# A change to a kernel

A Trainium2 kernel in Tile. Each change is traced through the code before it is run; then its result is given, and at the end why.

## The inputs

From the reference program:

~~~python
D_MODEL = 1024
BATCH = 1
SEQ = 512
DEPTH = 2
N_MIXERS = 2
CHUNK = 64
A_HEADS = 8
A_DK = 128
A_DV = 128
A_CONV = 5
A_W = A_HEADS * A_DK
A_VW = A_HEADS * A_DV
A_CONV_CH = 2 * A_W + A_VW
A_IN = 2 * A_W + 2 * A_VW + 4 * A_HEADS
B_HEADS = 4
B_DK = 128
B_DV = 256
B_RANK = 16
B_TAU = 16.0
B_KW = B_HEADS * B_DK
B_VW = B_HEADS * B_DV
B_IN = 2 * B_KW + 2 * B_VW + 2 * B_RANK
D_FF = 4 * D_MODEL
DEEPNORM_ALPHA = (2 * DEPTH) ** 0.25
DEEPNORM_BETA = (8 * DEPTH) ** -0.25
LN_EPS = 1e-5
RMS_EPS = 1e-6
N_A_LAYERS = (DEPTH + 1) // 2
N_B_LAYERS = DEPTH // 2
kernel_name = "hybrid_gdn_gla_deepnorm_encoder"
F32 = jnp.float32
_drawn_inputs = setup_inputs
def setup_inputs(seed: int = 0) -> dict:
    key = jax.random.key(seed)
    ks = jax.random.split(key, 20)
    nrm = jax.random.normal
    x = nrm(ks[0], (BATCH, SEQ, D_MODEL), F32)
    a_w_in = nrm(ks[1], (N_A_LAYERS, D_MODEL, A_IN), F32) * D_MODEL ** -0.5
    a_conv = nrm(ks[2], (N_A_LAYERS, A_CONV, A_CONV_CH), F32) * A_CONV ** -0.5
    a_alog = jnp.log(jax.random.uniform(ks[3], (N_A_LAYERS, 2, A_HEADS), F32, 1.0, 16.0))
    dt = jnp.exp(jax.random.uniform(ks[4], (N_A_LAYERS, 2, A_HEADS), F32, math.log(1e-3), math.log(1e-1)))
    a_dt_bias = dt + jnp.log(-jnp.expm1(-dt))
    a_norm_g = 1.0 + 0.02 * nrm(ks[5], (N_A_LAYERS, A_DV), F32)
    a_w_out = nrm(ks[6], (N_A_LAYERS, A_VW, D_MODEL), F32) * (A_VW ** -0.5 * DEEPNORM_BETA)
    b_w_in = nrm(ks[7], (N_B_LAYERS, D_MODEL, B_IN), F32) * D_MODEL ** -0.5
    b_gate_w2 = nrm(ks[8], (N_B_LAYERS, 2, B_RANK, B_KW), F32) * B_RANK ** -0.5
    b_gate_b = 0.1 * nrm(ks[9], (N_B_LAYERS, 2, B_KW), F32)
    b_norm_g = 1.0 + 0.02 * nrm(ks[10], (N_B_LAYERS, B_DV), F32)
    b_w_out = nrm(ks[11], (N_B_LAYERS, B_VW, D_MODEL), F32) * (B_VW ** -0.5 * DEEPNORM_BETA)
    ln1_g = 1.0 + 0.02 * nrm(ks[12], (DEPTH, D_MODEL), F32)
    ln1_b = 0.02 * nrm(ks[13], (DEPTH, D_MODEL), F32)
    mlp_w1 = nrm(ks[14], (DEPTH, D_MODEL, D_FF), F32) * D_MODEL ** -0.5
    mlp_w2 = nrm(ks[15], (DEPTH, D_FF, D_MODEL), F32) * (D_FF ** -0.5 * DEEPNORM_BETA)
    ln2_g = 1.0 + 0.02 * nrm(ks[16], (DEPTH, D_MODEL), F32)
    ln2_b = 0.02 * nrm(ks[17], (DEPTH, D_MODEL), F32)
    return {"x": x, "a_w_in": a_w_in, "a_conv": a_conv, "a_alog": a_alog, "a_dt_bias": a_dt_bias,
            "a_norm_g": a_norm_g, "a_w_out": a_w_out, "b_w_in": b_w_in, "b_gate_w2": b_gate_w2,
            "b_gate_b": b_gate_b, "b_norm_g": b_norm_g, "b_w_out": b_w_out, "ln1_g": ln1_g,
            "ln1_b": ln1_b, "mlp_w1": mlp_w1, "mlp_w2": mlp_w2, "ln2_g": ln2_g, "ln2_b": ln2_b}
def setup_inputs(seed=0):
    import zlib
    import numpy as np
    out = dict(_drawn_inputs(seed))
    spreads = {}
    factors = {'a_norm_g': 8.0, 'b_gate_b': 6.308, 'b_norm_g': 8.0}
    for name, (base, spread) in spreads.items():
        noise = np.random.default_rng([zlib.crc32(name.encode()), seed]).standard_normal(out[name].shape)
        drawn = base * np.exp(spread * noise) if base else spread * noise
        out[name] = __import__('jax').numpy.asarray(drawn.astype(out[name].dtype))
    for name, factor in factors.items():
        out[name] = (out[name] * factor).astype(out[name].dtype)
    return out
~~~

## The kernel

This version passes the check below. Parts that the changes do not touch are left out, as marked.

~~~python
import contextlib
import math
import numpy as np
import concourse.bass as bass
from concourse import mybir
from concourse.masks import make_identity
F32 = mybir.dt.float32
F32R = mybir.dt.float32r
BF16 = mybir.dt.bfloat16
F16 = mybir.dt.float16
AF = mybir.ActivationFunctionType
ALU = mybir.AluOpType
AX = mybir.AxisListType
PSUM = bass.MemoryType.PSUM
P = 128
S = 512
D = 1024
KT = D // P
NT = S // P
# ... lines 20 to 23 left out
class Ctx:
    def __init__(self, tc, nc, pools):
        self.tc, self.nc = tc, nc
        self.const, self.big, self.wst, self.whl, self.small = pools
        nc_ = nc
        self.ident = self.const.tile([P, P], F32, name="ident")
        make_identity(nc_, self.ident[:, :])
        self.xth = self.xtl = self.xt = None
        self.cols = None
        self.dma_i = 0
        nc.scalar.preload_act_table_set("natural_log_exp_and_others")
    def dma(self, out, in_):
        self.dma_i += 1
        eng = self.nc.sync
        eng.dma_start(out, in_)
    def exp_ln_after(self, ins):
        with self.tc.issue_after(ins.ins):
            self.nc.scalar.preload_act_table_set("natural_log_exp_and_others")
# ... lines 42 to 47 left out
    def in_order(self, engine):
        traced = self.nc.cur_bb.bb.instructions
        last = traced[-1]
        yield
        start = next(k for k in reversed(range(len(traced))) if traced[k] is last) + 1
        prev = None
        for i in list(traced[start:]):
            if i.engine == engine:
                if prev is not None:
# ... lines 57 to 61 left out
    def banks(self, **bufs):
        with contextlib.ExitStack() as es:
            self.psum = {tag: es.enter_context(self.tc.tile_pool(name="ps" + tag, bufs=n, space=PSUM))
                         for tag, n in bufs.items()}
            yield
    def bank(self, shape, dt, name, tag):
        return self.psum[tag].tile(list(shape), dt, name=name, tag=tag)
    def split(self, src, shape, pool=None):
        nc = self.nc
        if pool is None:
            hi = self.whl.tile(shape, F32R, name="wh", tag="wh")
            lo = self.whl.tile(shape, F32R, name="wl", tag="wl")
        else:
            pool, hi, lo, bufs = pool
            hi = pool.tile(shape, F32R, name=hi, tag=hi, bufs=bufs)
            lo = pool.tile(shape, F32R, name=lo, tag=lo, bufs=bufs)
# ... lines 78 to 87 stand in the diff
        return self.split(st, [P, 2, 512], pool)
    def mm3(self, ps, ah, al, bh, bl, start, stop, stick=False, **kw):
        mm = self.nc.tensor.matmul
        mm(ps, ah, bh, start=start, stop=False, **kw)
        with self.tc.high_priority() if stick else contextlib.nullcontext():
            mm(ps, ah, bl, start=False, stop=False, **kw)
            mm(ps, al, bh, start=False, stop=stop, **kw)
    def stack(self, src, times):
        nc = self.nc
        n = src.shape[-1]
        both = self.whl.tile([P, KT, n * (times + 1)], F32R, name="ws", tag="wh")
        hi = both[:, :, :n * times]
        if times > 1:
            nc.scalar.copy(hi.rearrange("p k (i n) -> p k i n", n=n), src.unsqueeze(2).to_broadcast([P, KT, times, n]))
        else:
            nc.scalar.copy(hi, src)
        self.low = nc.vector.tensor_tensor(both[:, :, n * times:], src, both[:, :, :n].bitcast(F32), ALU.subtract)
        return both, n * times
    def stacked(self, ps, w, n, xh, xl, start, stop):
        mm = self.nc.tensor.matmul
        mm(ps[:w.shape[-1]], w, xh, start=start, stop=stop, skip_group_check=True)
        mm(ps[:n], w[:, :n], xl, start=False, stop=stop, skip_group_check=True)
    def proj_cm(self, w, c0, tag, n=P, name="pj", parts=None):
        wh, wl = parts or self.wcols(w, c0, n)
        ps = self.bank([P, S], F32, name=name, tag=tag)
        for k in range(KT):
            self.mm3(ps[:n, :], wh[:, k, :], wl[:, k, :], self.xth[:, k, :], self.xtl[:, k, :],
                     k == 0, k == KT - 1)
        return ps
    def proj_halves(self, specs, between=None):
        between = between or {}
        out = [self.bank([P, S], F32, name=name, tag=tag) for _, name, tag in specs]
        for hf in range(2):
            sl = slice(hf * 256, hf * 256 + 256)
# ... lines 122 to 131 left out
    def new_x(self):
        self.xth = self.big.tile([P, KT, S], F32R, name="xth", tag="xth")
        self.xtl = self.big.tile([P, KT, S], F32R, name="xtl", tag="xtl")
    def xpose(self, t, src, tags=("tp",), qs=(0, 1), warm=None):
        nc = self.nc
        for q in qs:
# ... lines 138 to 143 left out
            hi = self.xth[:, 4 * q:4 * q + 4, t * P:(t + 1) * P]
            lo = self.xtl[:, 4 * q:4 * q + 4, t * P:(t + 1) * P]
            if self.cols is not None:
                cols, room = self.cols
# ... lines 148 to 152 left out
            last = nc.scalar.copy(hi, ps)
            nc.vector.tensor_tensor(lo, ps, hi.bitcast(F32), ALU.subtract)
        return last
    def xposes(self, t, *tags):
        src = self.xt[t]
# ... lines 158 to 162 left out
    def whiten(self, xs):
        nc = self.nc
        st = self.small.tile([P, 2, 6], F32, name="bst", tag="bst1", bufs=3)
# ... lines 166 to 196 left out
    def load_ln(self, g, b, tile, after=None):
        out = []
        for i in range(4):
            t = tile(i)
            src = (g, b)[i // 2]
# ... lines 202 to 206 left out
    def layernorm(self, z, out, par, last=False, split=1):
        nc = self.nc
        w = 512 // split
        st = self.small.tile([P, 2 * split, 6], F32, name="bst", tag=f"bst{split}", bufs=(4, 3, 2)[split])
        mv = self.small.tile([P, 2], F32, name="bmv", tag="bmv")
        rstd = self.small.tile([P, 1], F32, name="rstd", tag="rstd")
        for i in range(2 * split):
            nc.vector.bn_stats(st[:, i, :], z[i // split][:, i % split * w:i % split * w + w])
        nc.vector.bn_aggr(mv, st)
        self.rsqrt(rstd, mv[:, 1:2], 1, 1.0, LN_EPS)
        for q in range(2):
            nc.vector.scalar_tensor_tensor(out[q], z[q], mv[:, 0:1], par[q], ALU.subtract, ALU.mult)
        for q in range(2):
            if last or q == 0:
                nc.vector.scalar_tensor_tensor(out[q], out[q], rstd[:, 0:1], par[2 + q], ALU.mult, ALU.add)
            else:
                nc.scalar.mul(out[q], out[q], rstd[:, 0:1])
# ... lines 224 to 228 left out
    def out_part(self, w, ks, lhs, z, tag, hf):
        nc = self.nc
        ws = [self.wrows(w, k * P, hf * 512) for k in ks[::2]]
        for t in range(NT):
            ps = self.bank([P, 512], F32, name="oa", tag=tag)
            sl = slice(t * P, (t + 1) * P)
            for i, k in enumerate(ks):
                ah, al = lhs(k, sl)
                wh, wl = ws[i // 2]
                self.mm3(ps, ah, al, wh[:, i % 2, :], wl[:, i % 2, :], i == 0, i == len(ks) - 1)
            nc.vector.scalar_tensor_tensor(z[t][hf], z[t][hf], ALPHA, ps, ALU.mult, ALU.add)
    def out_pieces(self, w, ks, lhs, z, tag, halves=(0, 1), piece=2):
# ... lines 241 to 247 stand in the diff
                    wh, wl = ws[i // 2]
                    self.mm3(ps, ah, al, wh[:, i % 2, :], wl[:, i % 2, :], i == 0, i == len(ks) - 1)
                    if i == len(ks) - 1:
                        self.nc.vector.scalar_tensor_tensor(z[t][hf], z[t][hf], ALPHA, ps, ALU.mult, ALU.add)
                    if i % piece == piece - 1:
                        yield 0.68 * piece, 0.0
    def out_last(self, w, ks, lhs, z, tags, par, homes=None, xtags=("tp",), late=0, room=None):
        nc = self.nc
        homes = iter(homes or [None] * len(ks))
        ws = [[self.wrows(w, k * P, hf * 512, next(homes)) for k in ks[::2]] for hf in range(2)]
        banks = {}
        self.cols = room and (par, room)
        def part(t, hf, js):
            sl = slice(t * P, (t + 1) * P)
            if (t, hf) not in banks:
                banks[t, hf] = self.bank([P, 512], F32, name="ob", tag=tags[(2 * t + hf) % len(tags)])
                if not room:
                    nc.tensor.matmul(banks[t, hf], self.ident, z[t][hf], start=True, stop=False)
            for i in js:
                ah, al = lhs(ks[i], sl)
                wh, wl = ws[hf][i // 2]
                self.mm3(banks[t, hf], ah, al, wh[:, i % 2, :], wl[:, i % 2, :], room is not None and i == 0, i == len(ks) - 1)
        n, m = len(ks), len(ks) // 2
        with self.in_order(mybir.EngineType.PE) if late else contextlib.nullcontext():
            if late:
                for t in range(2):
                    for hf in range(2):
                        part(t, hf, range(m))
            for t in range(NT):
                for hf in range(2):
                    part(t, hf, range(m if late and t < 2 else 0, n))
                    if hf == 0 and 0 < late <= t:
                        self.xpose(t - late, self.xt[t - late], xtags)
                    if room:
                        nc.vector.tensor_tensor(self.xh(t)[hf], z[t][hf], banks[t, hf], ALU.add)
                if room:
                    self.whiten(self.xh(t))
                else:
                    self.layernorm([banks[t, hf] for hf in range(2)], self.xh(t), par, last=late and t == NT - 1)
                if not late:
                    self.xpose(t, self.xt[t], xtags)
        return [t for t in range(NT - late, NT)]
def mlp(c, w1, w2, g, b, left, before=None, out=None):
    tc, nc = c.tc, c.nc
    V, A, T = nc.vector, nc.scalar, nc.tensor
    G = 4
    GF = FF // G // P
    HF = GF // 2
    HT = S // 2
    with c.banks(pj=2, X=2, Y=2, Z=2), tc.tile_pool(name="mlp", bufs=2) as pool:
# ... lines 298 to 309 left out
        def raw():
            return pool.tile([P, 2, 512], F32, name="w2r", tag="w2r", bufs=8)
        def load(gi, i, j, after=None):
            for q in range(2):
                load_part(gi, i, j, q, after)
        def load_part(gi, i, j, q, after=None):
# ... lines 316 to 324 left out
        def t_pair(i):
            return tuple(pool.tile([P, HF, HT], F32R, name=f"t{2 * i + j}", tag=f"t{2 * i + j}", bufs=1) for j in range(2))
        def x_block(i, j):
            return tuple(t[:, HF * j:HF * j + HF, HT * i:HT * i + HT] for t in (c.xth, c.xtl))
        def combos():
            f = lambda t: t.bitcast(F32)
            tmp = pool.tile([P, 2, HF, HT], F32, name="tx", tag="h", bufs=3)
            u, v = tmp[:, 0], tmp[:, 1]
            a12, a21, a22 = x_block(0, 1), x_block(1, 0), x_block(1, 1)
            op = {1: x_block(0, 0), 2: a12, 4: a22}
            def pair_of(i, src, dst):
                A.copy(dst[0], src)
                V.tensor_tensor(dst[1], src, f(dst[0]), ALU.subtract)
                op[i] = dst
            def diff(out, a, b):
                V.tensor_tensor(out, f(a[0]), f(b[0]), ALU.subtract)
                V.tensor_tensor(out, out, f(a[1]), ALU.add)
                V.tensor_tensor(out, out, f(b[1]), ALU.subtract)
            def neg(out, a, b):
                V.scalar_tensor_tensor(out, a, -1.0, f(b[0]), ALU.mult, ALU.subtract)
                V.tensor_tensor(out, out, f(b[1]), ALU.subtract)
            diff(v, a22, a21)
            yield op
            pair_of(5, v, t_pair(0))
            yield op
            diff(u, op[1], a21)
            yield op
            neg(v, u, a22)
            yield op
            pair_of(6, v, t_pair(1))
            yield op
            if before:
                for t in range(NT):
                    c.affine(t, lnp)
                    yield op
            neg(v, v, a12)
            yield op
            pair_of(3, v, t_pair(2))
            yield op
            while not_done:
                yield op
            pair_of(7, u, a21)
        def urgent():
            return tc.high_priority()
        def pairs(op, hs):
            raws, ws = {}, {}
# ... lines 371 to 374 left out
                    raws[n, i] = t = c.wst.tile([P, KT, P], F32, name="wst", tag="wst")
# ... lines 376 to 396 left out
            def bank():
                return c.bank([P, S], F32, name="pq", tag="pj")[:, :HT]
# ... lines 399 to 404 left out
            for n in range(N):
# ... lines 406 to 414 left out
                Z = bank()
# ... lines 416 to 447 left out
        def pair(src, where="ah"):
            return c.split(src, [P, HF, HT], pool=ring(where))
        def add(t, hf, ps, op=ALU.add, cs=slice(0, 512)):
# ... lines 451 to 477 left out
        def seconds(hs, tail):
# ... lines 479 to 489 left out
            def banks(tag):
                return [c.bank([P, 512], F32, name="p" + tag, tag=tag) for _ in range(2)]
# ... lines 492 to 503 left out
            for m, (gi, i) in enumerate(seq):
# ... lines 505 to 507 left out
                Z = None if m == 0 else Z
                if m == 1:
                    Z = banks("Z")
# ... lines 511 to 538 left out
        def last(gi, hs):
# ... lines 540 to 577 left out
            def part(ps, t, hf, ks, cs=slice(0, 512)):
                sl = slice(t % 2 * P, t % 2 * P + P)
                for k in ks:
                    wh, wl = ws[4 * hf + k // 2]
                    ah, al = a[t // 2, k // HF]
                    c.mm3(ps[:, cs], ah[:, k % HF, sl], al[:, k % HF, sl], wh[:, k % 2, cs], wl[:, k % 2, cs],
                          k == 0, k == GF - 1)
# ... lines 585 to 613 left out
        specs = [(c.wcols(w1, f * P, pool=ring("ah") if f == 3 else None), "pj", ("pj", "pj", "X", "X")[f]) for f in range(4)]
        if before:
            rows = iter(pool.tile([P, 4, 4, P], F32, name="yt", tag="h", bufs=3)[:, i] for i in range(4))
# ... lines 617 to 621 left out
        with c.in_order(mybir.EngineType.PE), c.in_order(mybir.EngineType.Pool):
            hs = {0: h}
# ... lines 624 to 669 left out
        for _ in range(n):
# ... lines 671 to 675 left out
def sel_masks(c, pool, tmp, mark):
# ... lines 677 to 679 left out
    for w in (1, 2, 4, 8, 16, 32, 64, 128):
        f = tmp().rearrange("p (a b) -> p a b", b=w)
        first = nc.gpsimd.memset(f, 1.0)
# ... lines 683 to 690 left out
        if w != 2:
# ... lines 692 to 694 left out
            else:
                nc.gpsimd.tensor_tensor(prev, fl, prev, ALU.subtract)
# ... lines 697 to 700 left out
B_H, B_DV = 4, 256
class GlaConst:
    def __init__(self, c, pool, gate_b, norm_g, cols, ln):
        self.pool = pool
        self.load = lambda: (c.ln_cols(cols, *ln), self.fetch(c, pool, gate_b, norm_g))
    def fetch(self, c, pool, gate_b, norm_g):
        nc = c.nc
        self.gb = pool.tile([P, 2, B_H], F32, name="gb", bufs=1)
        ins = nc.gpsimd.dma_start(self.gb, gate_b.rearrange("n (h p) -> p n h", p=P), allow_slow_non_contiguous=True)
        c.after(ins, c.low)
        self.ngb = pool.tile([P, 2, B_H], F32, name="ngb", bufs=1)
        nc.gpsimd.tensor_scalar(self.ngb, self.gb, -1.0, None, ALU.mult)
        self.gcol = pool.tile([P, B_DV // P], F32, name="gcol", bufs=1)
        ins = nc.gpsimd.dma_start(self.gcol, norm_g.rearrange("(i p) -> p i", p=P), allow_slow_non_contiguous=True)
        c.after(ins, c.low)
# ... lines 716 to 729 stand in the diff
        gl3 = pool.tile([P, S], F32R, name="gl3", tag="gl3", bufs=1)
        nc.scalar.copy(gl3, gps)
        nc.vector.tensor_tensor(gl3[low, :], gps[low, :], gl3[low, :].bitcast(F32), ALU.subtract)
        w2f = c.wst.tile([P, 2, S], F32, name="w2f", tag="wst")
        nc.gpsimd.memset(w2f, 0.0)
        for d in range(2):
            for i in range(4):
                r = 32 * i + 16 * d
                c.dma(w2f[r:r + 16, d, :], gate_w2[d])
        low = slice(32, 64)
        w23 = pool.tile([P, 2, S], F32R, name="w23", tag="w23", bufs=1)
# ... lines 741 to 769 stand in the diff
                        heads[h + 1].gates(s // 32)
                level = heads[h + 1].levels() if h + 1 < H else iter(())
                heads[h].states(behind, level)
                after = heads[h].norm
            behind(2)
# ... lines 775 to 787 stand in the diff
        c, h = self.c, self.h
        V, A = c.nc.vector, c.nc.scalar
        gl3, w23, gb, ngb, _ = self.consts
        if d == 0:
            self.F = self.pool.tile([P, 2, S], F32, name="F", tag="F", bufs=2)
        ps = c.bank([P, S], F32, name="lg", tag="tp")
        c.nc.tensor.matmul(ps, w23[:, d, h * P:(h + 1) * P], gl3, start=True, stop=True)
        e = self.t2("ge", 1)
        A.activation(e, ps, AF.Abs, bias=gb[:, d, h:h + 1])
        A.activation(e, e, AF.Exp, scale=-1.0)
        A.activation(e, e, AF.Ln, bias=1.0)
        r = self.t2("gr", 1)
        A.activation(r, ps, AF.Relu, bias=ngb[:, d, h:h + 1], scale=-1.0)
        V.tensor_tensor(r, r, e, ALU.add)
        A.activation(self.F[:, 1 - d, :], r, AF.Exp, scale=-1.0 / 16.0)
    def qk(self, ps=None):
        c, h = self.c, self.h
        A = c.nc.scalar
# ... lines 806 to 813 stand in the diff
                        if k == KT - 1:
                            self.keep(i, t, bk)
                        yield
            else:
                self.keep(i, t, ps[i])
    def keep(self, i, t, ps):
        if i == 0:
# ... lines 821 to 853 stand in the diff
        t2 = self.t2
        F = self.F
        self.E = E = pool.tile([P, 2, S], F32, name="E", tag="E", bufs=1)
        c.nc.gpsimd.memset(E, 1.0)
        self.sc = sc = pool.tile([P, NT, P], F32, name="sc", tag="sc", bufs=2)
        def blk(t, s):
            return t.rearrange("p (b two s) -> p b two s", two=2, s=s)
        def diag(t, s):
            a = t[:, 0, :]
            return bass.AP(a.tensor, a.offset, [list(a.ap[0]), [2 * s, S // (2 * s)], [S + s, 2], [1, s]])
        def score(kh, qh):
            ps = c.bank([P, NT, P], F32, name="scp", tag="ac")
            for n in range(NT):
                sl = slice(n * P, (n + 1) * P)
                T.matmul(ps[:, n, :], kh[:, sl], qh[:, sl], start=True, stop=True)
            return ps
        def bm(s):
            return self.masks[s].unsqueeze(1).to_broadcast([P, NT, P])
        k2 = t2("ge", 1)
        A.mul(k2, k, 2.0)
        s = 1
        while s < P:
            qh = t2("qh")
            V.tensor_tensor(blk(qh, s), blk(q, s), diag(F, s), ALU.mult)
# ... lines 878 to 882 left out
            nb = S // (2 * s)
            def bc(i, half, idx):
                return blk(F[:, i, :], s)[:, :, half, idx:idx + 1].to_broadcast([P, nb, s])
# ... lines 886 to 888 left out
            a = F[:, 0, :]
            x = bass.AP(a.tensor, a.offset + s, [list(a.ap[0]), [2 * s, nb], [S - 1, 2], [0, s]])
            V.tensor_tensor(diag(F, s), diag(F, s), x, ALU.mult)
            yield s
            ps = score(kh, qh)
            if s == 1:
                A.copy(sc, ps)
                V.copy_predicated(sc, bm(0), score(k2, q))
            else:
# ... lines 898 to 904 stand in the diff
        kd, qd = [], []
        for d in range(2):
            x = t2(("ge", "gr")[d], 1)
            V.tensor_tensor(x, k, E[:, d, :], ALU.mult)
            kd.append(x)
        for d in range(2):
            x = t2("qd")
            V.tensor_tensor(x, q, F[:, 1 - d, :], ALU.mult)
            qd.append(x)
        kt = []
        for d in range(2):
            behind(1)
            ps = c.bank([P, NT, P], F32, name="kdp", tag="tp")
            for n in range(NT):
                T.transpose(ps[:, n, :], kd[d][:, n * P:(n + 1) * P], c.ident)
            o = pool.tile([P, NT, P], F32, name=f"kdt{d}", tag=f"kdt{d}", bufs=1)
            A.copy(o, ps)
# ... lines 922 to 924 left out
        for i in range(NT - 1):
            for d in range(2):
                if i < 2 and d == 0:
                    behind(1)
                n = i if d == 0 else NT - 1 - i
                ps = c.bank([P, B_DV], F32, name="stp", tag=("ac", "tp")[d])
                T.matmul(ps, kt[d][:, n, :], v[:, n, :], start=True, stop=True)
                nw = pool.tile([P, B_DV], F32, name=f"st{d}", tag=f"st{d}", bufs=3)
                if cur[d] is None:
                    A.copy(nw, ps)
                else:
                    tot = F[:, 1, n * P + P - 1:n * P + P] if d == 0 else F[:, 0, n * P:n * P + 1]
                    V.scalar_tensor_tensor(nw, cur[d], tot, ps, ALU.mult, ALU.add)
                states[d][n + 1 - 2 * d] = cur[d] = nw
        self.ss = c.small.tile([P, NT], F32, name="ss", tag="ss")
        self.ob = {}
        for n in (1, 2, 0, 3):
            behind(1)
            if n != 1 and n != 3:
                next(level, None)
            sl = slice(n * P, (n + 1) * P)
            ops = c.bank([P, B_DV], F32, name="op", tag=("ac", "tp")[n % 2])
            mm = [(sc[:, n, :], v[:, n, :])] + [(qd[d][:, sl], states[d][n]) for d in range(2) if n in states[d]]
            for i, (l, r) in enumerate(mm):
# ... lines 949 to 956 stand in the diff
        V, A, T = c.nc.vector, c.nc.scalar, c.nc.tensor
        gcol = self.consts[-1]
# ... lines 959 to 971 stand in the diff
NEG = -1e30
class GdnConst:
    def __init__(self, c, pool, pz, w_in, a_log, dt_bias, conv_w, norm_g, behind):
        self.c, self.pool = c, pool
        nc = c.nc
        G, V = nc.gpsimd, nc.vector
        self.cum = [pool.tile([P, P], F32, name=f"cum{d}", tag="vn", bufs=9) for d in range(2)]
        self.ones = pool.tile([P, P], F32, name="ones", tag="vn", bufs=9)
        V.memset(self.ones, 1.0)
        self.pz = pz
        self.eps = pool.tile([P, 2], F32, name="eps", bufs=1)
        V.memset(self.eps[:, 0:1], 1e-6)
        V.memset(self.eps[:, 1:2], math.log(0.5 * P * RMS_EPS))
        self.ng = pool.tile([P, 1], F32, name="ng", bufs=1)
        self.cw = pool.tile([P, 5, 24], F32, name="cw", bufs=1)
        with c.in_order(mybir.EngineType.Pool):
            self.gates(w_in, a_log, dt_bias, conv_w, norm_g, behind)
            self.masks()
    def tri(self, t, d, strict, keep, drop):
        G = self.c.nc.gpsimd
        first = G.memset(t, keep)
        G.affine_select(out=t, in_=t, compare_op=ALU.is_gt if strict else ALU.is_ge, fill=drop, base=0,
                        pattern=[[1 - 2 * d, P]], channel_multiplier=2 * d - 1)
        return first
    def masks(self):
        c, pool = self.c, self.pool
        G = c.nc.gpsimd
        self.idb = pool.tile([P, P], BF16, name="idb", bufs=1)
        G.tensor_copy(self.idb, c.ident)
# ... lines 1001 to 1045 left out
    def gates(self, w_in, a_log, dt_bias, conv_w, norm_g, behind):
        c, pool = self.c, self.pool
        nc = c.nc
        G, V = nc.gpsimd, nc.vector
        M = 4 * A_H
# ... lines 1051 to 1056 left out
        st = c.wst.tile([P, KT, M], F32, name="bst", tag="wst")
# ... lines 1058 to 1063 left out
        G.dma_start(self.ng, norm_g.unsqueeze(1), allow_slow_non_contiguous=True)
        with c.tc.issue_after(behind.ins):
            ws = c.stack(st, 1)
# ... lines 1067 to 1104 left out
        self.last = V.tensor_tensor(y, y, bc(coef, M), ALU.mult)
# ... lines 1106 to 1111 left out
        self.gc = pool.tile([P, NT, 2, 8], F32, name="gc", bufs=1)
# ... lines 1113 to 1118 left out
def gdn(c, w_in, conv_w, a_log, dt_bias, norm_g, w_out, ln_g, ln_b, x, gc):
    tc, nc = c.tc, c.nc
    with c.banks(ch=2, pj=3, tp=1, ac=2), tc.tile_pool(name="gdn", bufs=1) as pool:
# ... lines 1122 to 1125 left out
        last = load_x(c, x, ("ac", "ch", "tp"), pz[64])
        g = GdnConst(c, pool, pz, w_in, a_log, dt_bias, conv_w, norm_g, last)
        hi = [c.big.tile([P, 2, S], F32R, name=f"oh{t}", tag=f"xt{t}") for t in range(NT)]
        lo = [pool.tile([P, S], F32R, name="ol", tag="ol", bufs=A_H) for h in range(A_H)]
        heads = [GdnHead(c, pool, g, h, w_in, hi[h // 2][:, h % 2, :], lo[h]) for h in range(A_H)]
        lhs = lambda k, sl: (hi[k // 2][:, k % 2, sl], lo[k][:, sl])
        z = [[None, None] for t in range(NT)]
        early = list(range(6))
# ... lines 1134 to 1147 left out
        T = 41
# ... lines 1149 to 1185 left out
class GdnHead:
    def __init__(self, c, pool, g, h, w_in, ohi, olo):
        self.c, self.pool, self.g, self.h, self.w_in, self.ohi, self.olo = c, pool, g, h, w_in, ohi, olo
    def t2(self, name, bufs, dt=F32):
# ... lines 1190 to 1192 left out
    def bank(self, name, dt=F32, shape=(P, NT, P), tag="ac"):
        return self.c.bank(shape, dt, name, tag)
# ... lines 1195 to 1199 left out
        V, A, g = self.c.nc.vector, self.c.nc.scalar, self.g
# ... lines 1201 to 1206 left out
    def project(self, done):
        c, pool, g, h = self.c, self.pool, self.g, self.h
        A = c.nc.scalar
# ... lines 1210 to 1237 left out
    def rows(self, done):
        c, pool, g, h = self.c, self.pool, self.g, self.h
        V, A, T = c.nc.vector, c.nc.scalar, c.nc.tensor
# ... lines 1241 to 1256 left out
        A.activation(lnr, ssp, AF.Ln, bias=g.eps[:, 0:1])
        rw = c.small.tile([P, NT, 2], F32, name="rw", tag="rw")
        c0 = c.small.tile([P, NT, 2], F32, name="c0", tag="c0")
        self.cj = cj = c.small.tile([P, NT, 2], F32, name="cj", tag="cj")
        gc, lnb = g.gc[:, :, :, h], g.lnb[:, :, :, h]
        lk = lnr[:, 0, :].unsqueeze(2).to_broadcast([P, NT, 2])
        V.scalar_tensor_tensor(rw, lk, -0.5, gc, ALU.mult, ALU.add)
        rs = c.small.tile([P, NT, 6], BF16, name="rsp", tag="rsp")
# ... lines 1265 to 1279 left out
        A.activation(self.heps, self.heps, AF.Exp, bias=g.eps[:, 1:2])
        self.ew = c.small.tile([P, NT, 2], F32, name="neg", tag="neg")
# ... lines 1282 to 1287 left out
    def solve(self, done):
        c, pool, g, h = self.c, self.pool, self.g, self.h
        V, A, T, G = c.nc.vector, c.nc.scalar, c.nc.tensor, c.nc.gpsimd
# ... lines 1291 to 1318 left out
        ex, at = [], [self.t2("on", 2), kks]
        for d, ps in enumerate(eps):
# ... lines 1321 to 1358 left out
        def both(m, s):
            v = m.rearrange("p n (b two s) -> p (n b) two s", two=2, s=s)
            a, b = v[:, :, 0, :], v[:, :, 1, :]
            layout = [list(q) for q in a.ap]
            return bass.AP(a.tensor, a.offset, layout[:1] + [[b.offset - a.offset, 2]] + layout[1:])
# ... lines 1364 to 1385 left out
        ps = prod(ath, dd, 64, 0)
# ... lines 1387 to 1389 left out
        ps = prod(xd, pd, 64, 0)
# ... lines 1391 to 1404 left out
        qk = self.bank("qk")
# ... lines 1406 to 1425 left out
        ps = self.bank("ktp", tag="tp")
# ... lines 1427 to 1432 left out
    def recur(self, done):
        c, pool, g, h = self.c, self.pool, self.g, self.h
        V, A, T = c.nc.vector, c.nc.scalar, c.nc.tensor
# ... lines 1436 to 1439 left out
        def both(make):
            for d in range(2):
                make(d)
# ... lines 1443 to 1501 left out
    def finish(self, done):
# ... lines 1503 to 1506 left out
        V, A, T = c.nc.vector, c.nc.scalar, c.nc.tensor
        ss = c.small.tile([P, NT], F32, name="oss", tag="ss")
# ... lines 1509 to 1513 left out
        on = self.t2("fo", 1)
        V.tensor_tensor(on, op, rs_.unsqueeze(2).to_broadcast([P, NT, P]), ALU.mult)
        yield 1.6, 6.0
        otp = self.bank("otp", tag="ch")
        for n in range(NT):
            T.transpose(otp[:, n, :], on[:, n, :], c.ident)
        p = pool.tile([P, S], F32, name="p", tag="fo", bufs=1)
        V.scalar_tensor_tensor(p, otp.rearrange("p n i -> p (n i)"), g.ng[:, 0:1], self.sz, ALU.mult, ALU.mult)
        A.copy(self.ohi, p)
        V.tensor_tensor(self.olo, p, self.ohi.bitcast(F32), ALU.subtract)
# ... lines 1524 to 1527 left out
def body(tc, nc, a, out):
    with contextlib.ExitStack() as es:
        def pool(name, bufs, **kw):
            return es.enter_context(tc.tile_pool(name=name, bufs=bufs, **kw))
        c = Ctx(tc, nc, (pool("const", 1), pool("big", 1), pool("wst", 3), pool("whl", 3), pool("small", 3)))
        x = a["x"][0]
        with tc.tile_pool(name="gcst", bufs=1) as gp:
            cols = c.const.tile([P, 2, KT], F32, name="cols")
            gc = GlaConst(c, gp, a["b_gate_b"][0], a["b_norm_g"][0], cols, (a["ln1_g"][1], a["ln1_b"][1]))
            left = gdn(c, a["a_w_in"][0], a["a_conv"][0], a["a_alog"][0], a["a_dt_bias"][0], a["a_norm_g"][0],
                       a["a_w_out"][0], a["ln1_g"][0], a["ln1_b"][0], x, gc)
            mlp(c, a["mlp_w1"][0], a["mlp_w2"][0], a["ln2_g"][0], a["ln2_b"][0], left)
            left = gla(c, gc, a["b_w_in"][0], a["b_gate_w2"][0], a["b_w_out"][0], cols)
        mlp(c, a["mlp_w1"][1], a["mlp_w2"][1], a["ln2_g"][1], a["ln2_b"][1], left,
            (a["ln1_g"][1], a["ln1_b"][1]), out=out[0])
def kernel(**inputs):
# ... lines 1544 to 1550 stand in the diff
        arrays[f"in_{name}"] = v
        aps[name] = nc.dram_tensor(f"in_{name}", v.shape, mybir.dt.from_np(v.dtype), kind="ExternalInput").ap()
    out = nc.dram_tensor("out_0", (1, S, D), F32, kind="ExternalOutput").ap()
    with tile.TileContext(nc) as tc:
        body(tc, nc, aps, out)
    r = run_bass_kernel_spmd(nc, [arrays], core_ids=[0])
    return r.results[0]["out_0"]
~~~

## The check

Each version is built for the chip and then run in the instruction-level simulator with its race detector on. The run must end, and the outputs must be finite and agree with the reference within bounds. A version can fail by a data race, a semaphore race, a deadlock, NaN or inf, wrong values, a read of memory that it has not written, or a refusal by the build. The simulator fills memory that was never written with NaN and refuses most reads of bytes that still belong to an earlier tile. Tile gives a tile its slot at its first write; tiles of one tag take their slots in the order in which the code first writes them, while other ready work may be reordered; a deadlock over slots is found when the kernel is built.

## Change 1, to the kernel above

~~~diff
--- before.py
+++ after.py
@@ -78,10 +78,18 @@
         nc.scalar.copy(hi, src)
         self.low = nc.vector.tensor_tensor(lo, src, hi.bitcast(F32), ALU.subtract)
         return hi, lo
-    def wcols(self, w, c0, n=P, pool=None):
+    def split_by_dma(self, src, shape):
+        nc = self.nc
+        hi = self.whl.tile(shape, F32R, name="wh", tag="wh")
+        lo = self.whl.tile(shape, F32R, name="wl", tag="wl")
+        nc.scalar.copy(hi, src)
+        nc.scalar.mul(lo, hi.bitcast(F32), -1.0)
+        nc.gpsimd.dma_start(lo, src, accum_op=ALU.add)
+        return hi, lo
+    def wcols(self, w, c0, n=P, pool=None, by_dma=False):
         st = self.wst.tile([P, KT, n], F32, name="wst", tag="wst")
         self.dma(st, w[:, c0:c0 + n].rearrange("(k p) n -> p k n", p=P))
-        return self.split(st, [P, KT, n], pool)
+        return self.split_by_dma(st, [P, KT, n]) if by_dma else self.split(st, [P, KT, n], pool)
     def wrows(self, w, r0, c0, pool=None):
         st = self.wst.tile([P, 2, 512], F32, name="wst", tag="wst")
         self.dma(st, w[r0:r0 + 2 * P, c0:c0 + 512].rearrange("(k p) n -> p k n", p=P))
@@ -241,7 +249,7 @@
         for hf in halves:
             ws = [self.wrows(w, k * P, hf * 512) for k in ks[::2]]
             for t in range(NT):
-                ps = self.bank([P, 512], F32, name="oa", tag=tag)
+                ps = self.bank([P, 512], F32, name="oa", tag=tag[t % len(tag)] if isinstance(tag, tuple) else tag)
                 sl = slice(t * P, (t + 1) * P)
                 for i, k in enumerate(ks):
                     ah, al = lhs(k, sl)
@@ -716,14 +724,18 @@
 def gla(c, gc, w_in, gate_w2, w_out, cols):
     tc, nc = c.tc, c.nc
     H = B_H
-    with c.banks(ac=2, tp=2, pj=4), tc.tile_pool(name="gla", bufs=2) as pool:
-        oth = pool.tile([P, KT, S], F32R, name="oth", tag="oth", bufs=1)
-        otl = pool.tile([P, KT, S], F32R, name="otl", tag="otl", bufs=1)
+    with c.banks(ac=2, tp=2, X=2, Y=2), tc.tile_pool(name="gla", bufs=2) as pool:
+        o_tiles = {}
+        def o_pair(hs):
+            if hs not in o_tiles:
+                names = (("oth", "otl"), ("c7", "c3"))[hs]
+                o_tiles[hs] = [pool.tile([P, KT // 2, S], F32R, name=("oth", "otl")[i], tag=names[i], bufs=1) for i in range(2)]
+            return o_tiles[hs]
         gst = c.wst.tile([P, KT, 32], F32, name="gst", tag="wst")
         base = 2 * H * P + 2 * H * B_DV
         c.dma(gst, w_in[:, base:base + 32].rearrange("(k p) n -> p k n", p=P))
         specs = [(c.stack(gst, 3), "gps", "ac")]
-        specs += [(c.wcols(w_in, c0), nm, "pj") for c0, nm in ((0, "pjq"), (H * P, "pjk"))]
+        specs += [(c.wcols(w_in, c0), nm, "XY"[nm == "pjk"]) for c0, nm in ((0, "pjq"), (H * P, "pjk"))]
         with c.in_order(mybir.EngineType.PE):
             gps, *qk0 = c.proj_halves(specs, dict(zip(((2, 0), (2, 4)), c.xposes(NT - 1, "tp", "tp"))))
         low = slice(64, 96)
@@ -741,29 +753,33 @@
         nc.scalar.copy(w23, w2f)
         nc.vector.tensor_tensor(w23[low], w2f[low], w23[low].bitcast(F32), ALU.subtract)
         g = (gl3, w23, gc.gb, gc.ngb, gc.gcol)
-        heads = [GlaHead(c, pool, h, w_in, g, gc.masks, oth, otl) for h in range(H)]
+        heads = [GlaHead(c, pool, h, w_in, g, gc.masks, o_pair) for h in range(H)]
         z = [c.xh(t) for t in range(NT)]
-        lhs = lambda k, sl: (oth[:, k, sl], otl[:, k, sl])
+        lhs = lambda k, sl: tuple(t[:, k % 4, sl] for t in o_pair(k // 4))
         early = list(range(KT // 2))
+        vr = GlaValues(c, pool, w_in, heads)
         with c.in_order(mybir.EngineType.PE):
             list(heads[0].qk(qk0))
             heads[0].gates(0)
             heads[0].gates(1)
             def stream():
-                for h in range(H):
-                    yield from heads[h].vr()
-                    yield from heads[h + 1].qk() if h + 1 < H else c.out_pieces(w_out, early, lhs, z, "pj")
+                yield from vr.products(0)
+                yield from heads[1].qk()
+                yield from heads[2].qk()
+                yield from vr.products(2)
+                yield from heads[3].qk()
+                yield from c.out_pieces(w_out, early, lhs, z, ("X", "Y"))
             work = stream()
             def behind(n):
                 for _ in range(n):
                     next(work, None)
-            behind(8)
+            behind(14)
             after = None
             level = heads[0].levels()
             next(level)
             for h in range(H):
                 for s in level:
-                    behind(0 if s == 2 else 4 if s == 4 else 3)
+                    behind(FILL[h].get(s, 3))
                     if s == 8 and after:
                         after()
                     if s in (16, 32) and h + 1 < H:
@@ -775,13 +791,159 @@
             after()
             behind(99)
         c.new_x()
-        return c.out_last(w_out, list(range(KT // 2, KT)), lhs, z, ("pj",), cols,
-                          [None, (pool, "v", "sr", 2), (pool, "F", "F", 2), (pool, "v", "sr", 2)], late=2,
+        return c.out_last(w_out, list(range(KT // 2, KT)), lhs, z, ("X", "Y"), cols,
+                          [None, (pool, "c5h", "c5l", 1), (pool, "F", "F", 2), (pool, "c6h", "c6l", 1)], late=2,
                           room=lambda: pool.tile([P, 4, P], F32, name="yt", tag="kh", bufs=2))
+FILL = [{2: 0, 4: 4}, {4: 1, 8: 1, 16: 1, 32: 2, 64: 1}, {4: 0, 8: 0, 16: 8, 32: 8, 64: 8}, {4: 1, 8: 1, 16: 1, 32: 1, 64: 1}]
+class GlaValues:
+    ORDER = (1, 2, 5, 6, 7, 4, 3)
+    BY_DMA = (2, 7, 4, 3)
+    STEPS = {1: ((0, 0),), 5: ((0, 1),), 6: ((1, 1),), 4: ((1, 0),), 2: ((1, 0),), 7: ((0, 1), (1, 1)), 3: ((1, 1),)}
+    def __init__(self, c, pool, w_in, heads):
+        self.c, self.pool, self.w_in, self.heads = c, pool, w_in, heads
+        self.op = {}
+    def block(self, i, j):
+        hk, ht = KT // 2, S // 2
+        return tuple(t[:, hk * j:hk * j + hk, ht * i:ht * i + ht] for t in (self.c.xth, self.c.xtl))
+    def combos(self, u):
+        c, pool, op = self.c, self.pool, self.op
+        V, A = c.nc.vector, c.nc.scalar
+        f = lambda t: t.bitcast(F32)
+        K2, HT = KT // 4, S // 2
+        v = [pool.tile([P, K2, HT], F32, name="cv", tag=f"kdt{i}", bufs=1) for i in range(2)]
+        u = [u[:, i * K2:(i + 1) * K2, :] for i in range(2)]
+        part = lambda x, i: tuple(t[:, i * K2:(i + 1) * K2, :] for t in x)
+        a11, a12, a21, a22 = [self.block(i, j) for i in range(2) for j in range(2)]
+        op.update({1: a11, 2: a12, 4: a22})
+        def diff(out, a, b):
+            V.tensor_tensor(out, f(a[0]), f(b[0]), ALU.subtract)
+            V.tensor_tensor(out, out, f(a[1]), ALU.add)
+            V.tensor_tensor(out, out, f(b[1]), ALU.subtract)
+        def neg(out, a, b):
+            V.scalar_tensor_tensor(out, a, -1.0, f(b[0]), ALU.mult, ALU.subtract)
+            V.tensor_tensor(out, out, f(b[1]), ALU.subtract)
+        def pair_of(i, src, names):
+            op[i] = [pool.tile([P, KT // 2, HT], F32R, name=n, tag=n, bufs=1) for n in names]
+            for k in range(2):
+                hi, lo = part(op[i], k)
+                A.copy(hi, src[k])
+                V.tensor_tensor(lo, src[k], f(hi), ALU.subtract)
+        both = lambda fn, out, a, b: [fn(out[k], a[k] if isinstance(a, list) else part(a, k), part(b, k)) for k in range(2)]
+        both(diff, v, a22, a21)
+        yield
+        pair_of(5, v, ("c5h", "c5l"))
+        yield
+        both(diff, u, a11, a21)
+        yield
+        both(neg, v, u, a22)
+        yield
+        pair_of(6, v, ("c6h", "c6l"))
+        yield
+        t = [pool.tile([P, KT // 2, S], F32R, name=n, tag=n, bufs=1) for n in ("c7", "c3")]
+        for i, x, src in ((7, t[0], u), (3, t[1], v)):
+            if i == 3:
+                both(neg, v, v, a12)
+            op[i] = [x[:, :2, :].rearrange("p a (b t) -> p (a b) t", b=2), x[:, 2:, :].rearrange("p a (b t) -> p (a b) t", b=2)]
+            for k in range(2):
+                hi, lo = part(op[i], k)
+                A.copy(hi, src[k])
+                V.tensor_tensor(lo, src[k], f(hi), ALU.subtract)
+            yield
+    def products(self, h):
+        c, pool = self.c, self.pool
+        V, A, G = c.nc.vector, c.nc.scalar, c.nc.gpsimd
+        heads = self.heads[h:h + 2]
+        for x in heads:
+            x.vs = pool.tile([P, NT, 2 * B_DV], F32, name="vs", tag="vs", bufs=2)
+        vs = [x.vs for x in heads]
+        raw, ws = {}, {}
+        def fetch(t, i, j, q, add):
+            rows = slice((4 * i + 2 * q) * P, (4 * i + 2 * q + 2) * P)
+            v0 = 2 * B_H * P + (h + j) * B_DV
+            for n, c0 in enumerate((v0, v0 + B_H * B_DV)):
+                dst = t[:, :, n * B_DV:(n + 1) * B_DV]
+                src = self.w_in[rows, c0:c0 + B_DV].rearrange("(k p) n -> p k n", p=P)
+                if add:
+                    G.dma_start(dst, src, accum_op=ALU.add)
+                else:
+                    c.dma(dst, src)
+        def load(i, q):
+            if i in (5, 6, 4):
+                t = raw[1, q]
+            elif i == 1:
+                t = pool.tile([P, 2, 2 * B_DV], F32, name="ch", tag="ch", bufs=2)
+            else:
+                t = c.wst.tile([P, 2, 2 * B_DV], F32, name="wst", tag="wst")
+            for n, b in enumerate(self.STEPS[i]):
+                fetch(t, *b, q, n > 0 or i in (5, 6, 4))
+            raw[i, q] = t
+        def split(i, q):
+            t = raw[i, q]
+            ws[i, q] = c.split_by_dma(t, [P, 2, 2 * B_DV]) if i in self.BY_DMA else c.split(t, [P, 2, 2 * B_DV])
+        first = self.combos(vs[1][:, 0:2, :].rearrange("p a (b t) -> p (a b) t", b=2)) if h == 0 else iter(())
+        order = self.ORDER
+        for q in range(2):
+            load(1, q)
+        for q in range(2):
+            load(2, q)
+        for q in range(2):
+            split(1, q)
+            load(5, q)
+        next(first, None)
+        for m, i in enumerate(order):
+            nx = order[m + 1] if m + 1 < len(order) else None
+            if i == 1:
+                X = [c.bank([P, 2 * B_DV], F32, name="pjv", tag="X") for _ in range(2)]
+            elif i in (2, 5):
+                Y = [c.bank([P, 2 * B_DV], F32, name="pjv", tag="Y") for _ in range(2)]
+            bk = Y if i in (2, 5, 3) else X
+            for un in range(4):
+                q, j = divmod(un, 2)
+                if nx and j == 0:
+                    split(nx, q)
+                    nn = {2: 6, 5: 7, 6: 4, 7: 3}.get(nx if nx != 2 else None)
+                    if i == 1:
+                        pass
+                    if nx == 5:
+                        load(6, q)
+                        load(7, q)
+                    elif nx == 6:
+                        load(4, q)
+                    elif nx == 7:
+                        load(3, q)
+                if j == 1:
+                    next(first, None)
+                wh, wl = ws[i, q]
+                ah, al = self.op[i]
+                sl = slice(j * P, (j + 1) * P)
+                for k in (2 * q, 2 * q + 1):
+                    c.mm3(bk[j], ah[:, k, sl], al[:, k, sl], wh[:, k % 2, :], wl[:, k % 2, :],
+                          i in (1, 2, 5) and k == 0, k == 3, skip_group_check=True)
+                if q:
+                    with c.tc.high_priority():
+                        if i == 1:
+                            A.copy(vs[0][:, j, :], X[j])
+                        elif i == 2:
+                            V.tensor_tensor(vs[0][:, j, :], vs[0][:, j, :], Y[j], ALU.add)
+                        elif i == 5:
+                            A.mul(vs[1][:, 2 + j, :], Y[j], -1.0)
+                        elif i == 6:
+                            A.mul(vs[1][:, j, :], X[j], -1.0)
+                        elif i == 7:
+                            V.tensor_tensor(vs[1][:, 2 + j, :], vs[1][:, 2 + j, :], X[j], ALU.subtract)
+                        elif i == 4:
+                            A.copy(vs[0][:, 2 + j, :], X[j])
+                        else:
+                            V.tensor_tensor(vs[1][:, j, :], vs[1][:, j, :], Y[j], ALU.subtract)
+                if i == order[-1] and un == 3:
+                    for x in vs:
+                        last = A.activation(x[:, :, B_DV:], x[:, :, B_DV:], AF.Silu)
+                    c.exp_ln_after(last)
+                yield
 class GlaHead:
-    def __init__(self, c, pool, h, w_in, consts, masks, oth, otl):
+    def __init__(self, c, pool, h, w_in, consts, masks, o_pair):
         self.c, self.pool, self.h, self.w_in = c, pool, h, w_in
-        self.consts, self.masks, self.oth, self.otl = consts, masks, oth, otl
+        self.consts, self.masks, self.o_pair = consts, masks, o_pair
     def t2(self, name, bufs=2):
         return self.pool.tile([P, S], F32, name=name, tag=name, bufs=bufs)
     def gates(self, d):
@@ -806,8 +968,8 @@
         self.q, self.k = self.t2("q"), self.t2("k")
         for i, (t, nm) in enumerate(((self.q, "pjq"), (self.k, "pjk"))):
             if ps is None:
-                wh, wl = c.wcols(self.w_in, (i * B_H + h) * P)
-                bk = c.bank([P, S], F32, name=nm, tag="pj")
+                wh, wl = c.wcols(self.w_in, (i * B_H + h) * P, by_dma=True)
+                bk = c.bank([P, S], F32, name=nm, tag="XY"[i])
                 for k in range(KT):
                     c.mm3(bk, wh[:, k, :], wl[:, k, :], c.xth[:, k, :], c.xtl[:, k, :], k == 0, k == KT - 1)
                     if k % 2:
@@ -821,33 +983,6 @@
             self.c.nc.scalar.mul(t, ps, float(P) ** -0.5)
         else:
             self.c.nc.scalar.copy(t, ps)
-    def vr(self):
-        c, h, pool = self.c, self.h, self.pool
-        A = c.nc.scalar
-        v0 = 2 * B_H * P + h * B_DV
-        r0 = v0 + B_H * B_DV
-        self.v = pool.tile([P, NT, B_DV], F32, name="v", tag="v", bufs=2)
-        self.sr = pool.tile([P, NT, B_DV], F32, name="sr", tag="sr", bufs=2)
-        ps = None
-        for q in range(KT // 2):
-            st = c.wst.tile([P, 2, 2 * B_DV], F32, name="wst", tag="wst")
-            rows = slice(2 * q * P, 2 * (q + 1) * P)
-            for i, c0 in enumerate((v0, r0)):
-                c.dma(st[:, :, i * B_DV:(i + 1) * B_DV], self.w_in[rows, c0:c0 + B_DV].rearrange("(k p) n -> p k n", p=P))
-            wh, wl = c.split(st, [P, 2, 2 * B_DV])
-            if ps is None:
-                ps = [c.bank([P, 2 * B_DV], F32, name="pjv", tag="pj") for _ in range(NT)]
-            for t in range(NT):
-                sl = slice(t * P, (t + 1) * P)
-                for j in range(2):
-                    k = 2 * q + j
-                    c.mm3(ps[t], c.xth[:, k, sl], c.xtl[:, k, sl], wh[:, j, :], wl[:, j, :], k == 0, k == KT - 1)
-                if q == KT // 2 - 1:
-                    A.copy(self.v[:, t, :], ps[t][:, :B_DV])
-                    last = A.activation(self.sr[:, t, :], ps[t][:, B_DV:], AF.Silu)
-                    if t == NT - 1:
-                        c.exp_ln_after(last)
-                yield
     def levels(self):
         c, pool, q, k = self.c, self.pool, self.q, self.k
         V, A, T = c.nc.vector, c.nc.scalar, c.nc.tensor
@@ -898,7 +1033,8 @@
                 V.copy_predicated(sc, bm(s), ps)
             s *= 2
     def states(self, behind, level):
-        c, pool, q, k, v, sc = self.c, self.pool, self.q, self.k, self.v, self.sc
+        c, pool, q, k, sc = self.c, self.pool, self.q, self.k, self.sc
+        v = self.vs[:, :, :B_DV]
         V, A, T = c.nc.vector, c.nc.scalar, c.nc.tensor
         t2 = self.t2
         F, E = self.F, self.E
@@ -949,8 +1085,7 @@
                 T.matmul(ops, l, r, start=i == 0, stop=i == len(mm) - 1)
             o = pool.tile([P, B_DV], F32, name="o", tag="o", bufs=4)
             A.copy(o, ops)
-            sq = pool.tile([P, B_DV], F32, name="sq", tag="sq", bufs=1)
-            A.activation(sq, o, AF.Square, accum_out=self.ss[:, n:n + 1])
+            A.activation(ops, o, AF.Square, accum_out=self.ss[:, n:n + 1])
             self.ob[n] = o
     def norm(self):
         c, h = self.c, self.h
@@ -959,13 +1094,12 @@
         rs = c.small.tile([P, NT], F32, name="rs", tag="rs")
         c.rsqrt(rs, self.ss, NT, 1.0 / B_DV, RMS_EPS)
         for n, o in self.ob.items():
-            V.scalar_tensor_tensor(o, o, rs[:, n:n + 1], self.sr[:, n, :], ALU.mult, ALU.mult)
+            V.scalar_tensor_tensor(o, o, rs[:, n:n + 1], self.vs[:, n, B_DV:], ALU.mult, ALU.mult)
         for i in range(2):
             ps = c.bank([P, NT, P], F32, name="otp", tag="tp")
             for n in range(NT):
                 T.transpose(ps[:, n, :], self.ob[n][:, i * P:(i + 1) * P], c.ident)
-            hi = self.oth[:, 2 * h + i, :].rearrange("p (n t) -> p n t", n=NT)
-            lo = self.otl[:, 2 * h + i, :].rearrange("p (n t) -> p n t", n=NT)
+            hi, lo = [t[:, 2 * h % 4 + i, :].rearrange("p (n t) -> p n t", n=NT) for t in self.o_pair(h // 2)]
             A.mul(hi, ps, gcol[:, i:i + 1])
             V.scalar_tensor_tensor(lo, ps, gcol[:, i:i + 1], hi.bitcast(F32), ALU.mult, ALU.subtract)
 A_H = 8
@@ -1544,7 +1678,7 @@
     import concourse.bacc as bacc
     import concourse.tile as tile
     from concourse.bass_utils import run_bass_kernel_spmd
-    nc = bacc.Bacc("TRN2", target_bir_lowering=False, num_devices=1)
+    nc = bacc.Bacc("TRN2", target_bir_lowering=False, num_devices=1, dynamic_dma_scratch_size=4096)
     arrays, aps = {}, {}
     for name in _INS:
         v = np.ascontiguousarray(inputs[name])
~~~

### Trace

1. Hunks in order.
 - `split_by_dma`, `wcols(by_dma)`: tags `wh`/`wl`, a Pool-queue accumulating DMA from SBUF into an F32R tile.
 - `out_pieces`: a tuple of PSUM tags indexed by `t % len(tag)`.
 - `gla`: banks become ac 2, tp 2, X 2, Y 2; `o_pair` makes [P,4,512] pairs on tags oth/otl and c7/c3; new stream order, `behind(14)`, `FILL`; `out_last` homes c5h/c5l, F, c6h/c6l.
 - `GlaValues`: a seven-product scheme for v and r of two heads, with tags vs, kdt0/kdt1, c5*, c6*, c7, c3, ch, wst.
 - `GlaHead`: `qk` on X/Y with `by_dma=True`; `vr` removed; `states`/`norm` read `vs`; the Square output goes into the PSUM tile `ops`.
 - `Bacc`: `dynamic_dma_scratch_size=4096`.

2. `split_by_dma`. `scalar.copy(hi, src)`, then `scalar.mul(lo, hi.bitcast(F32), -1.0)`, then `gpsimd.dma_start(lo, src, accum_op=ALU.add)` gives src − hi. Is the queue legal? The Trainium skill, on DMA, gives both accumulate and cast (a float32r destination always casts) to GpSimd only, and this is that queue. The page also warns that an accumulating DMA loses writes landing in between; `lo` has one earlier writer, ordered by Tile's dependency, and its readers are later matmuls. Legal.

3. Does the algebra hold? Row halves and contraction halves give a11..a22; weights are Bij.
 - The combos are 5: a22−a21; 7: a11−a21; 6: a21−a11−a22; 3: a11+a22−a21−a12.
 - Weights by `STEPS`: 1 B00; 5 B00+B01; 6 adds B11; 4 adds B10; 2 B10; 7 B01+B11; 3 B11.
 - Head 0, first rows: P1+P2 = a11B00+a12B10.
 - Head 1, last rows: −P5−(P1+P6+P7). B00: −a22+a21−a11−a21+a11+a22 = 0; B01: a21; B11: a22.
 - Head 0, last rows: P1+P6+P7+P4 = a21B00+a22B10.
 - Head 1, first rows: −(P1+P6)−(P5+P3) = a11B01+a12B11.
 All four quadrants come out right.

4. PSUM accumulation. X opens at i=1 with `i in (1, 2, 5) and k == 0`, then 6, 7, 4 add without start. Each j has its own 512-column bank, so no second start clears its bits, and reads between products do not change them. Y is taken for 2, evacuated, then taken again for 5 with a fresh start, and 3 adds. X holds two banks throughout; Y's second pair waits on evacuations already emitted by i=2. Closed by `skip_group_check=True` together with those starts.

5. Combos timing. One `next(first)` comes before the loop and two per product. i=1: pair 5, then u. i=2: v, then pair 6. i=5: pair 7 at un 1, pair 3 at un 3. Every `self.op[i]` is ready when read. Does u, which lives in `vs[1][:, 0:2, :]`, get overwritten early? Its last reads are at i=5 un 1; the first overwrite is `A.mul(vs[1][:, j, :], X[j], -1.0)` at i=6. The code order is safe, and Tile holds the write behind the reads.

6. Slots of wh/wl (3). At un 0 of i, ws[i,0], ws[i,1] and ws[nx,0] are live: three. At un 2, ws[i,0] was last read at un 1, so ws[nx,1] takes its place. For wst (3): raw[2,0], raw[2,1], raw[7,0]; then raw[7,1] takes raw[2,0]'s slot, whose `split(2, 0)` came during i=1. raw[3,0] and raw[3,1] follow raw[2,1] and raw[7,0], both split by then. ch has two slots and the accumulated loads reuse them after each split. No cycle.

7. Stream counts. `products` yields 28 times and `qk` 8.
 - Head 0: 14, then FILL 0+4+3·4 = 16, total 30; so vs is complete before `states`, and two units of heads[1].qk are done. In `states` there are two kt calls, two i calls, n=1 and n=2: six more, eight in all, just before `next(level, None)` reads head 1's q and k. Exact.
 - n=0 and n=3 give two units of heads[2].qk; FILL[1] adds 6, again 8.
 - `states` of head 1 then runs eight units of `products(2)`.

8. Does `products(2)` wait on vs for ever? Head 2's vs is first written in unit 3 and needs head 0's slot; `norm(0)` was emitted at s == 8 of head 1. Head 3's vs is first written at i=5, unit 11; only 8 units run before head 2's levels, and FILL[2] is 0 at 4 and 8, so `after()` emits `norm(1)` before the 8 at s == 16. Then 8+24 = 32 covers 28 and four units of heads[3].qk; `states` of head 2 supplies the rest before n=2. The slots close.

9. Tag reuse. `o_pair(1)` takes c7/c3 at `norm(2)`, after every product that reads op 7 and op 3 was emitted. `out_pieces` starts in `states` of head 2, after `norm(1)` filled `o_pair(0)`. Indices `2 * h % 4 + i` and `k % 4` agree. The kdt tiles are 2 KiB in both uses; c5, c6 and F are 4 KiB, as `[P, 2, 512]` needs. `out_last` opens four banks as X, Y, X, Y: two each, which fits.

10. `A.activation(ops, o, AF.Square, accum_out=...)` writes fp32 PSUM from ScalarE, a 4-byte write, legal; `ops` had been copied to `o`. Silu runs after all eight row blocks of both vs tiles are written, at un == 3 of the last product, followed by `exp_ln_after`. Sound.

11. Space. oth/otl with c7/c3 equal the old 32 KiB, and vs equals v and sr. Added are 16 KiB for c5/c6 and 8 KiB for ch; sq gives back 1 KiB and the smaller scratch 12 KiB: about 11 KiB net, whose total cannot be formed from printed lines. Does the 4 KiB ring hold the new DMAs? `split_by_dma` has 128 contiguous runs and `fetch` 256, so 8 to 16 per engine, against 256 sixteen-byte descriptors per 4 KiB. The `gb` load's 1024 elements come to 64 per engine. Some older Pool loads stand in left-out lines.

12. Weighing: no printed line breaks an order, a slot or the algebra. The riskiest new access is the accumulate into `lo`, closed by the Pool queue's accumulate and Tile's ordering; next is the reuse of vs, closed by FILL[2]. What remains is a build refusal over space, the ring or the F32R accumulate. The forecast is that the version will pass.

Verdict before the run: it passes the check (chance of passing: 68 in 100).

### Result

The version passed the check.

## Why change 1 passed

A near version deadlocked:

~~~text
DeadlockException: Deadlock detected!
Tile vs_9961 (needed by I-10210, InstActivation from kernel.py::929) is waiting for a slot of tag 'vs' (without tag= or offset=, a tile's tag is its name) of pool 'gla' (bufs=2); all of that tag's slots are held by vs_9235, vs_9960.
Tile E_10737 (needed by I-10738, InstMemset from kernel.py::992) is waiting for a slot of tag 'E' (without tag= or offset=, a tile's tag is its name) of pool 'gla' (bufs=1); all of that tag's slots are held by E_10306.
[cut]
~~~

From that version to this one:

~~~diff
--- before.py
+++ after.py
@@ -795,5 +795,5 @@
                           [None, (pool, "c5h", "c5l", 1), (pool, "F", "F", 2), (pool, "c6h", "c6l", 1)], late=2,
                           room=lambda: pool.tile([P, 4, P], F32, name="yt", tag="kh", bufs=2))
-FILL = [{2: 0, 4: 4}, {2: 0, 4: 4}, {2: 0, 4: 4}, {2: 0, 4: 4}]
+FILL = [{2: 0, 4: 4}, {4: 1, 8: 1, 16: 1, 32: 2, 64: 1}, {4: 0, 8: 0, 16: 8, 32: 8, 64: 8}, {4: 1, 8: 1, 16: 1, 32: 1, 64: 1}]
 class GlaValues:
     ORDER = (1, 2, 5, 6, 7, 4, 3)
~~~

The tightest place is the reuse of the two `vs` slots. The message names the tag: head 3's `vs_9961`, first written by an activation, waits on slots held by `vs_9235` (head 1, from the code's order) and `vs_9960` (head 2). Counted from the diff's line numbers, line 929 is `A.mul(vs[1][:, 2 + j, :], Y[j], -1.0)`, which head 3 first reaches in the 11th unit of `products(2)`.

Recount: 14 + 16 + 8 = 38 units by the end of head 0's `states`. `products(2)` starts after 28 + 16 = 44, so the write is unit 55. With `{2: 0, 4: 4}` for every head, head 1's levels 4 to 64 take 4 + 3·4 = 16, reaching 54. The first `behind(1)` in head 1's `states` then emits unit 55, ahead of that head's own reads of `vs` and ahead of `norm(1)`. By the code, TensorE's fixed order then closes the cycle: unit 61's matmul into `X[0]` must follow unit 59's evacuation, which writes the same unplaced tile, and the output matmuls of head 1 for `n` of 0 and 3, which read `vs`, stand behind unit 61.

In this version `FILL[1]` takes 6, reaching 44, and `states` 8 more, reaching 52. `FILL[2]` is 0 at 4 and 8, so `after()` emits `norm(1)` first; unit 55 falls in the 8 at `s == 16`. By the counts, `FILL[1]` removes this fault; the old entry for head 2 beside it would reach 56 at level 4, ahead of `norm(1)`, and only 74 of the 80 units that must be emitted before head 3's levels read `q` and `k` (not run). The rule, a slot passes on only after its holder's last reader, comes from the message and the code. The wait on `E` is likely its consequence.

On a chip. No chip run of this version is shown, and a pass in the simulator leaves that open.

The trace in hindsight. The forecast was right. Step 8 decided it, with step 7's counts: unit 3 after `norm(0)`, unit 11 after `norm(1)`, and 8 + 24 = 32 all recount correctly. Step 12 ranked the accumulate into `lo` above the `vs` reuse, though the near run failed at `vs`; its credit to `FILL[2]` needs `FILL[1]` beside it, as step 7 had counted. The pass settles for the build and simulator the doubts over space, the descriptor ring and the F32R accumulate. Step 11 rested on unseen older Pool loads and an assumed meaning of the scratch size.

To carry over. When a generator of work is interleaved with heads that share a two-slot tag, count its units to the first write of each new tile, and check that the holder's last reader is emitted earlier.
